# A change to a kernel

A Trainium2 kernel in Tile. Each change is traced through the code before it is run; then its result is given, and at the end why.

## The inputs

From the reference program:

~~~python
D_MODEL = 2048
BATCH = 1
SEQ = 512
DEPTH = 1
CTX_LEN = 256
GRID_W = 64
MIX_WIDTH = D_MODEL
MLSTM_HEAD_DIM = 128
MLSTM_HEADS = (MIX_WIDTH // 2) // MLSTM_HEAD_DIM
MLSTM_WIDTH = MLSTM_HEADS * MLSTM_HEAD_DIM
MLSTM_CHUNK = 128
DIFF_V_DIM = 128
DIFF_QK_DIM = DIFF_V_DIM // 2
DIFF_HEADS = (MIX_WIDTH - MLSTM_WIDTH) // DIFF_V_DIM
DIFF_WIDTH = DIFF_HEADS * DIFF_V_DIM
ROPE_FREQS = DIFF_QK_DIM // 4
ROPE_BASE = 10000.0
Q_BLOCK = 128
D_FF = 5632
CONV_W = 3
N_MOD = 6
EPS = 1e-6
OFF_MQ = 0
OFF_MK = MLSTM_WIDTH
OFF_MV = 2 * MLSTM_WIDTH
OFF_MO = 3 * MLSTM_WIDTH
OFF_MG = 4 * MLSTM_WIDTH
OFF_DQ = OFF_MG + 4 * MLSTM_HEADS
OFF_DK = OFF_DQ + DIFF_HEADS * 2 * DIFF_QK_DIM
OFF_DV = OFF_DK + DIFF_HEADS * 2 * DIFF_QK_DIM
IN_COLS = OFF_DV + DIFF_WIDTH
kernel_name = "hybrid_mlstm_diffattn_convffn_dit_block"
~~~

The reference program's inputs, by name, type and shape:

~~~text
x: float32 [1, 512, 2048]
c: float32 [1, 2048]
ctx: float32 [1, 256, 2048]
c_ctx: float32 [2048]
w_mod: float32 [1, 2048, 12288]
b_mod: float32 [1, 12288]
g_pre_mix: float32 [1, 2048]
g_post_mix: float32 [1, 2048]
w_in: float32 [1, 2048, 7200]
b_gate: float32 [1, 4, 8]
conv_qk_w: float32 [1, 3, 2048]
conv_qk_b: float32 [1, 2048]
g_mlstm: float32 [1, 1024]
lambda_q1: float32 [1, 64]
lambda_k1: float32 [1, 64]
lambda_q2: float32 [1, 64]
lambda_k2: float32 [1, 64]
g_diff: float32 [1, 128]
w_out: float32 [1, 2048, 2048]
g_pre_ffn: float32 [1, 2048]
g_post_ffn: float32 [1, 2048]
w_up: float32 [1, 2048, 11264]
conv_ffn_w: float32 [1, 3, 11264]
conv_ffn_b: float32 [1, 11264]
w_down: float32 [1, 5632, 2048]
~~~

## The kernel

This version passes the check below. Parts that the changes do not touch are left out, as marked.

~~~python
from contextlib import ExitStack
import concourse.bass as bass
import concourse.tile as tile
from concourse import mybir
F32 = mybir.dt.float32
F32R = mybir.dt.float32r
AF = mybir.ActivationFunctionType
ALU = mybir.AluOpType
AX = mybir.AxisListType
PSUM = bass.MemoryType.PSUM
DRAM = bass.MemoryType.DRAM
P = 128
D = 2048
KT = 16
TL = 512
TC = 256
TA = TL + TC
NH = 8
DFF = 5632
NFF = DFF // P
EPS = 1e-6
LAM_INIT = 0.8 - 0.6
QS = 64 ** -0.5
KS = 128 ** -0.5
MQ, MK, MV, MO, DQ, DK, DV = 0, 8, 16, 24, 32, 40, 48
MG = 56
FIRST = [MQ, MQ + 1, MQ + 2, MQ + 3, MO, MO + 1, MO + 2, MO + 3, DQ, DQ + 1, DQ + 2, DQ + 3]
BLOCKS = [1, 1, 2, 3, 3, 3, 3]
MIXG = [[0, 1, 2, 3], [8, 9, 10, 11], [4, 5, 12, 13], [6, 7, 14, 15]]
def _cols(layout):
    off = 0
    out = {}
    for n, w in layout:
        out[n] = (off, off + w)
        off += w
    return out, off
COLS, NCOLS = _cols([
# ... lines 38 to 40 left out
TABS, NTABS = _cols([
# ... lines 42 to 45 left out
class Prog:
    def __init__(self, tc, I, out):
        self.tc, self.nc, self.I, self.out = tc, tc.nc, I, out
        self.pin = False
        self.ntick = 0
        self.later = []
        self.queues = ([], [])
    def mm(self, *a, **k):
        return self.pe(self.nc.tensor.matmul(*a, **k))
    def tr(self, out, in_, ident):
        return self.pe(self.nc.tensor.transpose(out, in_, ident))
    def pe(self, ins):
        if self.pin:
            self.tc.keep_in_program_order(ins)
        return ins
    def tick(self):
        if not self.pin:
            return
        self.ntick += 1
        while self.later and self.later[0][0] <= self.ntick:
            self.later.pop(0)[1]()
        q = self.queues[self.ntick % 2]
        if q and next(q[0], True):
            q.pop(0)
    def defer(self, n, fn):
        if self.pin:
            self.later.append((self.ntick + n, fn))
        else:
            fn()
    def slot(self, name, dt=F32):
        return self.p_slot.tile([P, 512], dt, tag="slot", name=name)
    def load_w(self, src, n, act=False):
        his, los = [], []
        if act:
            bh, bl = self.act("wact"), self.act("wact")
            for j in range(n // 1024):
                raw = self.p_raw.tile([P, 1024], F32, tag="raw", name="raw")
                self.nc.sync.dma_start(raw, src[:, j * 1024:(j + 1) * 1024])
                js = slice(2 * j, 2 * j + 2)
                self.split(bh[:, js, :], bl[:, js, :], raw.rearrange("p (a b) -> p a b", a=2))
            his, los = ([t[:, j, :] for j in range(n // 512)] for t in (bh, bl))
            n = 0
        for j in range(n // 512):
            if j % 2 == 0:
                w = min(1024, n - j * 512)
                raw = self.p_raw.tile([P, 1024], F32, tag="raw", name="raw")
                self.nc.sync.dma_start(raw[:, :w], src[:, j * 512:j * 512 + w])
            hi = self.p_w.tile([P, 512], F32R, tag="whi", name="whi")
            lo = self.p_w.tile([P, 512], F32R, tag="wlo", name="wlo")
            self.split(hi, lo, raw[:, j % 2 * 512:(j % 2 + 1) * 512])
            his.append(hi)
            los.append(lo)
        def get(o, w):
            p, q = o // 512, o % 512
            return his[p][:, q:q + w], los[p][:, q:q + w]
        return get
    def wide_w(self):
        hi = self.p_x.tile([P, 1024], F32R, tag="vhi", name="vhi")
        lo = self.p_x.tile([P, 1024], F32R, tag="vlo", name="vlo")
        return hi, lo
    def act(self, name):
        return self.p_act.tile([P, 4, 512], F32R, tag="act", name=name)
    def split(self, hi, lo, src, keep=False):
        a = self.nc.scalar.copy(hi, src)
        b = self.nc.vector.tensor_tensor(lo, src, hi.bitcast(F32), ALU.subtract)
        if keep:
            self.tc.keep_in_program_order(a)
            self.tc.keep_in_program_order(b)
    def mm3(self, ps, whi, wlo, ahi, alo, start, stop, **k):
        mm = self.mm
        mm(ps, whi, ahi, start=start, stop=False, **k)
        mm(ps, whi, alo, start=False, stop=False, **k)
        mm(ps, wlo, ahi, start=False, stop=stop, **k)
    def setup(self, ctx):
        nc, tc, I = self.nc, self.tc, self.I
        e = ctx.enter_context
        self.p_c = e(tc.tile_pool(name="const", bufs=1))
        self.p_slot = e(tc.tile_pool(name="slots", bufs=30))
        self.p_act = e(tc.tile_pool(name="acts", bufs=8))
        self.p_raw = e(tc.tile_pool(name="raw", bufs=3))
        self.p_w = e(tc.tile_pool(name="w", bufs=4))
        self.p_s = e(tc.tile_pool(name="small", bufs=2))
        self.ps_mm = e(tc.tile_pool(name="ps_mm", bufs=2, space=PSUM))
        self.ps_cx = e(tc.tile_pool(name="ps_cx", bufs=1, space=PSUM))
        self.ps_big = e(tc.tile_pool(name="ps_big", bufs=1, space=PSUM))
        self.ps_sm = e(tc.tile_pool(name="ps_sm", bufs=3, space=PSUM))
        self.dram = e(tc.tile_pool(name="scr", bufs=1, space=DRAM))
        n = COLS["lam"][0]
        self.cols = self.p_c.tile([P, n], F32, name="cols")
        self.tabs = self.p_c.tile([P, NTABS], F32, name="tabs")
        nc.sync.dma_start(self.cols, I["cols"][:, :n])
        nc.sync.dma_start(self.tabs, I["tabs"])
        self.ident = self.T("ident")
        self.ones = self.T("ones")
        self.mhalf = self.p_c.tile([P, 8], F32, name="mhalf")
        nc.vector.memset(self.mhalf, -0.5)
    def C(self, n):
        a, b = COLS[n]
        return self.cols[:, a:b]
    def T(self, n):
        a, b = TABS[n]
        return self.tabs[:, a:b]
    def rstd(self, dst, ss, n, scale):
        nc = self.nc
        nc.vector.tensor_scalar(dst, ss, scale, EPS, ALU.mult, ALU.add)
        nc.gpsimd.tensor_tensor(dst, dst, self.mhalf[:, :n], ALU.pow)
    def rms_bcast(self, xs, w, name):
        nc = self.nc
        def tmp(n):
            return self.p_st.tile([P, 512], F32, tag=n, name=name + n, bufs=1 if n == "racc" else 2)
        acc = tmp("racc")
        for k in range(KT):
            if k == 0:
                nc.scalar.activation(acc[:, :w], xs[0], AF.Square)
            else:
                sq = tmp("rsq")
                nc.scalar.activation(sq[:, :w], xs[k], AF.Square)
                nc.vector.tensor_tensor(acc[:, :w], acc[:, :w], sq[:, :w], ALU.add)
        n = w // P
        pss = self.ps_sm.tile([P, 512], F32, tag="sm", name=name + "_ss")
        for j in range(n):
            self.mm(pss[:, j:j + 1], acc[:, j * P:(j + 1) * P], self.ones[:, 0:1], start=True, stop=True)
        r = self.p_s.tile([P, 4], F32, tag="r4", name=name + "_r")
        self.rstd(r[:, :n], pss[:, :n], n, 1.0 / D)
# ... lines 170 to 172 left out
        psb = self.ps_sm.tile([P, 512], F32, tag="sm", name=name + "_b")
        self.mm(psb[:, :w], self.ones, dg[:, :w], start=True, stop=True)
        rb = tmp("rrb")
        nc.scalar.copy(rb[:, :w], psb[:, :w])
        return rb
    def mod_a(self, kt):
        nc, I = self.nc, self.I
        ps = self.ps_big.tile([P, 1024], F32, tag="big", name="mod")
        for half in range(2):
            raw = self.p_mr.tile([P, 2048], F32, tag="mraw", name="mraw")
            nc.sync.dma_start(raw, I["wmA"][kt, :, half * 2048:(half + 1) * 2048])
            for j in range(8):
                kc = half * 8 + j
                q = kc % 4
                self.mm(ps[32 * q:32 * q + 32, :256], self.csil[:, kc, :], raw[:, j * 256:(j + 1) * 256],
                                 start=kc < 4, stop=kc >= 12, skip_group_check=True, tile_position=(0, 32 * q))
        res = self.p_st.tile([P, 256], F32, tag="mres", name="mres")
        nc.scalar.copy(res[:, :256], ps[:, :256])
        pc = self.ps_cx.tile([P, 512], F32, tag="cx", name="modc")
        self.mm(pc[:, 0:2], res[:, 0:128], self.T("sel"), start=True, stop=True)
        self.mm(pc[:, 2:4], res[:, 128:256], self.T("sel"), start=True, stop=True)
        a = self.C("bA")
        nc.vector.tensor_scalar(self.modc[:, kt, 0:2], pc[:, 0:2], a[:, 2 * kt:2 * kt + 1], None, ALU.add)
        nc.vector.tensor_scalar(self.modc[:, kt, 2:4], pc[:, 2:4], self.bA1[:, kt:kt + 1],
                                self.C("gpm")[:, kt:kt + 1], ALU.add, ALU.mult)
    def modulate_in(self, kt, which, x, rb, w, hi, lo):
        nc = self.nc
        s = self.modc[:, kt, 2 + which:3 + which]
        sh = self.modc[:, kt, which:which + 1]
        nc.vector.tensor_tensor(x, x, rb[:, :w], ALU.mult)
        nc.scalar.activation(hi, x, AF.Identity, bias=sh, scale=s)
        nc.vector.tensor_scalar(x, x, s, sh, ALU.mult, ALU.add)
        nc.vector.tensor_tensor(lo, x, hi.bitcast(F32), ALU.subtract)
    def modb_steps(self):
        nc, I = self.nc, self.I
        for q in range(4):
            for cc in range(4):
                acc = None
                for kg in range(8):
                    raw = self.f_tile("raw") if q == 3 else self.p_raw.tile([P, 1024], F32, tag="raw", name="raw")
                    nc.sync.dma_start(raw, I["wmB"][q, cc, kg // 2, :, kg % 2 * 1024:(kg % 2 + 1) * 1024])
                    yield
                    if acc is None:
                        acc = self.slot("macc")
                    for j in range(2):
                        kc = kg * 2 + j
                        c = self.c1[:, kc:kc + 1]
                        r = raw[:, j * 512:(j + 1) * 512]
                        if kc == 0:
                            ins = nc.vector.tensor_scalar(acc, r, c, None, ALU.mult)
                        else:
                            ins = nc.vector.scalar_tensor_tensor(acc, r, c, acc, ALU.mult, ALU.add)
                        self.tc.keep_in_program_order(ins)
                self.defer(12, lambda q=q, cc=cc, acc=acc: self.modb_cols(q, cc, acc))
                yield
    def modb_cols(self, q, cc, acc):
        nc = self.nc
        pc = self.ps_sm.tile([P, 512], F32, tag="sm", name="modr")
        for j in range(4):
            self.mm(pc[:, j:j + 1], acc[:, j * P:(j + 1) * P], self.ones[:, 0:1], start=True, stop=True)
        ks = slice(q * 16 + cc * 4, q * 16 + cc * 4 + 4)
        r = self.mcol[:, ks]
        nc.vector.tensor_tensor(r, pc[:, :4], self.C("bB")[:, ks], ALU.add)
        if q != 1:
            gs = slice((0, 0, 1, 2)[q] * 16 + cc * 4, (0, 0, 1, 2)[q] * 16 + cc * 4 + 4)
            nc.vector.scalar_tensor_tensor(r, r, 1.0 if q == 2 else 0.0, self.C("gB")[:, gs], ALU.add, ALU.mult)
        if q in (0, 3) and cc == 3:
            self.defer(6, lambda: self.modb_row(q))
    def modb_row(self, q):
        pc = self.ps_sm.tile([P, 512], F32, tag="sm", name="modr")
        self.tr(pc[:16, :P], self.mcol[:, q * 16:q * 16 + 16], self.ident)
        t = self.p_s.tile([16, P], F32, tag="mrow", name="mrow", bufs=1)
        self.nc.vector.tensor_copy(t, pc[:16, :P])
        self.nc.gpsimd.dma_start(self.gg_d[q // 3].rearrange("(a b) -> a b", b=P), t)
    def phase_in(self):
        nc, I = self.nc, self.I
        pc = self.p_c
        self.modc = pc.tile([P, KT, 4], F32, name="modc_sb")
        self.bA1 = pc.tile([P, KT], F32, name="bA1")
        self.c1 = pc.tile([P, KT], F32, name="c1")
        self.nlam = pc.tile([P, 1], F32, name="nlam")
        self.gg_d = self.dram.tile([2, D], F32, name="gg_d")
        self.mcol = pc.tile([P, 64], F32, name="mcol")
        lam = self.slot("lam")[:, :256]
        nc.sync.dma_start(lam, I["cols"][:, COLS["lam"][0]:])
        lam = lam.rearrange("p (a b) -> p a b", b=64)
        lt = self.slot("lt")[:, :128].rearrange("p (a b) -> p a b", b=64)
        l2 = self.p_s.tile([P, 2], F32, tag="l2", name="l2")
        nc.vector.tensor_tensor(lt, lam[:, 0::2, :], lam[:, 1::2, :], ALU.mult)
        nc.vector.reduce_sum(l2, lt, axis=AX.X)
        nc.scalar.activation(l2, l2, AF.Exp)
        nc.vector.tensor_tensor(self.nlam, l2[:, 1:2], l2[:, 0:1], ALU.subtract)
        nc.vector.tensor_scalar(self.nlam, self.nlam, -LAM_INIT, None, ALU.add)
        self.steps = self.modb_steps()
        self.nstep = 0
        self.mix = [None] * KT
        self.mix_d = self.dram.tile([KT, P, TL], F32, name="mix_d")
        self.acc_d = self.dram.tile([48, P, TL], F32, name="acc_d")
        self.acc = {}
        with self.tc.tile_pool(name="start", bufs=2) as self.p_st, \
                self.tc.tile_pool(name="mraw", bufs=4) as self.p_mr:
# ... lines 274 to 279 left out
        with self.tc.tile_pool(name="at1", bufs=1) as self.p_at1, \
                self.tc.tile_pool(name="cst", bufs=2) as self.p_cst, \
                self.tc.tile_pool(name="a3", bufs=14) as self.p_a3:
            self.attn_setup()
            self.pin = True
            self.gates_in(*self.proj(MG, True))
            self.queues[0].append(self.gates())
            for h in range(NH):
                if h >= 5:
                    for base in (MQ, MO, DQ):
                        self.lat_tile(base + h)
                elif h >= 1:
                    for base in (MQ, MO, DQ):
                        t = self.slot("accr")
                        nc.sync.dma_start(t, self.acc_d[base + h])
                        self.acc[base + h] = t
                hd = Head()
                self.diff_q(hd, h)
                self.diff_k(hd, h, *self.proj(DK + h, True))
                self.diff_v(hd, h, *self.proj(DV + h, True))
                self.queues[1].append(self.diff_rest(hd, h))
                self.mlstm_qo(hd, h)
                self.mlstm_k(hd, h, *self.proj(MK + h, True))
                self.mlstm_v(hd, h, *self.proj(MV + h, True))
                self.queues[0].append(self.mlstm_rest(hd, h))
            self.phase_out_1()
            while self.queues[0] or self.queues[1] or self.later:
                self.tick()
            self.pin = False
    def step(self, limit):
        if self.nstep < limit:
            self.nstep += 1
            next(self.steps, None)
    def lat_tile(self, m):
        ps, _ = self.proj(m, False)
        self.acc[m] = self.slot("acc")
        self.nc.scalar.copy(self.acc[m], ps)
    def spill(self, ms):
        for m in ms:
            self.nc.gpsimd.dma_start(self.acc_d[m], self.acc.pop(m))
    def startup(self):
        nc, I = self.nc, self.I
        self.csil = self.p_st.tile([P, KT, 32], F32, name="csil", bufs=1)
        c2 = self.C("c2").rearrange("p (k j) -> p k j", j=2)
        th = self.p_st.tile([P, KT, 2], F32, name="cth", bufs=1)
# ... lines 325 to 327 left out
        nc.vector.tensor_scalar(self.csil[:, :, 0:2], th, 0.5, None, ALU.mult)
        nc.vector.tensor_scalar(self.c1, th[:, :, 0], 0.5, None, ALU.mult)
        nc.vector.tensor_scalar(self.bA1, self.C("bA").rearrange("p (k j) -> p k j", j=2)[:, :, 1], 1.0, None, ALU.add)
        xs = []
        for k in range(KT):
            t = self.slot("xT")
            nc.sync.dma_start(t, I["xT"][k])
            xs.append(t)
        rb = self.rms_bcast(xs, TL, "rx")
        self.ah = [self.act("lhi") for _ in range(4)]
        self.al = [self.act("llo") for _ in range(4)]
        def prep(kt):
            self.mod_a(kt)
            hi, lo = self.hl(kt)
            self.modulate_in(kt, 0, xs[kt], rb, TL, hi, lo)
        prep(0)
        n = kt0 = woff = 0
        for b, nk in enumerate(BLOCKS):
            if b == 5:
                self.context_stats()
            for part in range(3):
# ... lines 349 to 351 left out
                k1 = kt0 + nk
                if b + 1 < len(BLOCKS) and part < BLOCKS[b + 1]:
                    prep(k1 + part)
                for j in range(4):
                    m = FIRST[part * 4 + j]
                    n += 1
                    if n % 5 < 2:
                        ps = self.ps_mm.tile([P, 512], F32, tag="mm", name="mm0")
                    else:
                        ps = self.ps_sm.tile([P, 512], F32, tag="sm", name="mm0")
                    for k2 in range(nk):
                        self.mm3(ps, *get((j * nk + k2) * P, P), *self.hl(kt0 + k2), k2 == 0, k2 == nk - 1)
                    if b == 0:
                        self.acc[m] = self.slot("acc")
                        nc.scalar.copy(self.acc[m], ps)
                    else:
                        nc.vector.tensor_tensor(self.acc[m], ps, self.acc[m], ALU.add)
            kt0 += nk
    def context_stats(self):
        nc, I = self.nc, self.I
        self.cxs = []
        for k in range(0, KT, 2):
            if k % 8 == 0:
                c4 = self.p_mr.tile([P, 2048], F32, tag="mraw", name="cT")
            t = c4[:, k % 8 * TC:(k % 8 + 2) * TC]
            nc.sync.dma_start(t.rearrange("p (k t) -> p k t", k=2), I["cT"][k // 2])
            self.cxs += [t[:, :TC], t[:, TC:]]
        self.rbc = self.rms_bcast(self.cxs, TC, "rc")
    def context(self):
        self.chl = []
        for kt in range(KT):
            t = self.slot("chl", F32R)
            self.modulate_in(kt, 1, self.cxs[kt], self.rbc, TC, t[:, :TC], t[:, TC:])
            self.chl.append(t)
    def hl(self, kt):
        return self.ah[kt // 4][:, kt % 4, :], self.al[kt // 4][:, kt % 4, :]
    def proj(self, m, with_ctx):
        get = self.load_w(self.I["w1"][m], 2048)
        psl = self.ps_mm.tile([P, 512], F32, tag="mm", name="mm")
        psc = None
        if with_ctx:
            psc = self.ps_cx.tile([P, 512], F32, tag="cx", name="cx")[:, :TC]
        for g in range(4):
            for kt in range(4 * g, 4 * g + 4):
                self.mm3(psl, *get(kt * P, P), *self.hl(kt), kt == 0, kt == KT - 1)
                if kt % 2 == 1:
                    self.tick()
            if with_ctx:
                for kt in range(4 * g, 4 * g + 4):
                    c = self.chl[kt]
                    self.mm3(psc, *get(kt * P, P), c[:, :TC], c[:, TC:], kt == 0, kt == KT - 1)
                self.tick()
            if g == 3 or g == 1 or g == 2 and with_ctx:
                self.step(108)
        return psl, psc
    def attn_setup(self):
        nc = self.nc
        pa = self.p_at1
        self.cos = self.slot("cos")
        self.sin = self.slot("sin")
        nc.gpsimd.dma_start(self.cos, self.I["rope"][0])
        nc.gpsimd.dma_start(self.sin, self.I["rope"][1])
        self.cw = pa.tile([P, 16, 4], F32, name="cw")
        c = self.C("cqk").rearrange("p (a b) -> p a b", b=4)
        nc.vector.tensor_scalar(self.cw[:, 0:8, :], c[:, 0:8, :], 0.5, None, ALU.mult)
        nc.vector.tensor_scalar(self.cw[:, 8:16, :], c[:, 8:16, :], 0.5 * KS, None, ALU.mult)
        self.gml = pa.tile([P, 8], F32, name="gml")
        nc.vector.tensor_scalar(self.gml, self.C("gml"), 0.5, None, ALU.mult)
        self.gdf = pa.tile([P, 1], F32, name="gdf")
        nc.vector.tensor_scalar(self.gdf, self.C("gdf"), 1.0 - LAM_INIT, None, ALU.mult)
    def gates_in(self, psl, psc):
        nc = self.nc
        bg = self.C("bg")
        self.gl, self.gc = self.slot("g_lat"), self.slot("g_ctx")[:, :TC]
        nc.scalar.activation(self.gl, psl, AF.Identity, bias=bg)
        nc.scalar.activation(self.gc, psc, AF.Identity, bias=bg)
    def gates(self):
        nc = self.nc
        R = 40
        pg = self.p_s
        gl, gc = self.gl, self.gc
        if True:
            def g(name):
                return self.p_a3.tile([R, TA], F32, tag="a3", name=name)
# ... lines 436 to 445 left out
            nc.scalar.activation(L_, L_, AF.Ln, bias=1.0)
            nc.vector.scalar_tensor_tensor(F_, F_, 0.0, L_, ALU.min, ALU.subtract)
            nc.vector.memset(L_, 1.0)
            nc.vector.memset(L_[0:8, 0:TA:P], 0.0)
# ... lines 450 to 453 left out
            nc.vector.tensor_tensor_scan(b_[32:40, ::-1], L_[32:40, ::-1], F_[32:40, ::-1], 0.0, ALU.mult, ALU.add)
            nc.vector.tensor_tensor(I_, I_, b_, ALU.subtract)
            nc.vector.memset(L_, 0.0)
            nc.vector.tensor_copy(L_[0:8, P:TA:P], b_[0:8, P - 1:TA - 1:P])
# ... lines 458 to 460 left out
            mp = pg.tile([R, 6], F32, name="g_mp")
            ml = pg.tile([R, 6], F32, name="g_ml")
            dl = pg.tile([R, 6], F32, name="g_dl")
# ... lines 464 to 468 left out
            nc.vector.tensor_copy(ml[32:40, :], M_[32:40, 0:TA:P])
            nc.vector.tensor_tensor(dl, mp, ml, ALU.subtract)
            def v3(t):
                return t.rearrange("r (c t) -> r c t", t=P)
            def bc(t):
                return t.unsqueeze(2).broadcast_to([R, 6, P])
            W_ = F_
            S_ = L_
            nc.vector.tensor_tensor(v3(W_), bc(mp), v3(M_), ALU.subtract)
            nc.scalar.activation(W_, W_, AF.Exp)
            nc.vector.tensor_tensor(v3(S_), v3(I_), bc(ml), ALU.subtract)
            nc.vector.tensor_scalar(S_[0:8, 0:P], S_[0:8, 0:P], dl[0:8, 1:2], None, ALU.add)
            nc.vector.tensor_scalar(S_[32:40, TA - P:TA], S_[32:40, TA - P:TA], dl[32:40, 4:5], None, ALU.add)
# ... lines 482 to 485 left out
            self.row_d = self.dram.tile([2, 2, NH, TL], F32, name="row_d")
            self.dec_d = self.dram.tile([2, NH, 6], F32, name="dec_d")
# ... lines 488 to 492 left out
            self.dec = self.p_at1.tile([P, 2, NH, 6], F32, name="dec")
            nc.gpsimd.dma_start(self.dec.rearrange("p a b c -> p (a b c)"),
                                self.dec_d.rearrange("a b c -> (a b c)").unsqueeze(0).broadcast_to([P, 96]))
            for _ in range(9):
                yield
            pa = self.p_at1
            self.acol = pa.tile([P, 6, 2, 8], F32, name="acol")
            self.wscol = pa.tile([P, 6, 2, 8], F32, name="wscol")
            self.flcol = pa.tile([P, 6, 2, 8], F32, name="flcol")
            for src, dst in ((I_, self.acol), (S_, self.wscol), (b_, self.flcol)):
                ps = self.ps_sm.tile([P, 512], F32, tag="sm", name="gt")
                for j in range(6):
                    self.tr(ps[:, j * R:(j + 1) * R], src[:, j * P:(j + 1) * P], self.ident[:R, :R])
                pv = ps[:, :6 * R].rearrange("p (a b) -> p a b", b=R)
                for d in range(2):
                    nc.scalar.copy(dst[:, :, d, :], pv[:, :, 32 * d:32 * d + 8])
                yield
    def conv3(self, dst, src, w, n):
        nc = self.nc
        nc.scalar.activation(dst, src, AF.Identity, bias=w[:, 3:4], scale=w[:, 1:2])
        nc.vector.scalar_tensor_tensor(dst[:, 1:n], src[:, 0:n - 1], w[:, 0:1], dst[:, 1:n], ALU.mult, ALU.add)
        nc.vector.scalar_tensor_tensor(dst[:, 0:n - 1], src[:, 1:n], w[:, 2:3], dst[:, 0:n - 1], ALU.mult, ALU.add)
    def mlstm_qo(self, hd, h):
        nc = self.nc
        q = self.slot("q")
        self.conv3(q, self.acc.pop(MQ + h), self.cw[:, h, :], TL)
        th = self.slot("qth")
        nc.scalar.activation(th, q, AF.Tanh)
        nc.vector.scalar_tensor_tensor(q, th, 1.0, q, ALU.add, ALU.mult)
        hd.q = q
        to = self.acc.pop(MO + h)
        nc.scalar.activation(to, to, AF.Tanh, scale=0.5)
        nc.vector.tensor_scalar(to, to, 1.0, self.gml[:, h:h + 1], ALU.add, ALU.mult)
        hd.to = to
    def mlstm_k(self, hd, h, psl, psc):
        nc = self.nc
        k = self.p_a3.tile([P, 774], F32, tag="a3", name="k")
        th = self.p_a3.tile([P, 774], F32, tag="a3", name="kth")
        w = self.cw[:, 8 + h, :]
        self.conv3(k[:, 0:TC], psc, w, TC)
        self.conv3(k[:, TC:TA], psl, w, TL)
        nc.scalar.activation(th[:, :TA], k[:, :TA], AF.Tanh, scale=1.0 / KS)
        nc.vector.scalar_tensor_tensor(k[:, :TA], th[:, :TA], 1.0, k[:, :TA], ALU.add, ALU.mult)
        hd.k = k
    def tr6(self, src, name):
        out = []
        for a, n in ((0, 4), (4, 2)):
            ps = self.ps_sm.tile([P, 512], F32, tag="sm", name=name)
            for j in range(n):
                self.tr(ps[:, j * P:(j + 1) * P], src[:, (a + j) * P:(a + j + 1) * P], self.ident)
            out.append((a, n, ps[:, :n * P].rearrange("p (c d) -> p c d", d=P)))
        return out
    def v_in(self, psl, psc):
        vt = self.p_a3.tile([P, 774], F32, tag="a3", name="vt")
        self.nc.scalar.copy(vt[:, 0:TC], psc)
        self.nc.scalar.copy(vt[:, TC:TA], psl)
        return vt
    def v_nat(self, vt, w):
        v = self.p_a3.tile([P, 6, 129], F32, tag="a3", name="v")
        for a, n, pv in self.tr6(vt, "vtp"):
            self.nc.scalar.copy(v[:, a:a + n, 0:P], pv)
        if w > P:
            self.nc.vector.memset(v[:, :, P:P + 1], 1.0)
        return v
    def mlstm_v(self, hd, h, psl, psc):
        hd.v = self.v_in(psl, psc)
    def mlstm_rest(self, hd, h):
# ... lines 560 to 580 left out
        for d in range(2):
            t = self.p_a3.tile([P, 774], F32, tag="a3", name="kw")
# ... lines 583 to 593 left out
        pss = self.ps_sm.tile([P, 512], F32, tag="sm", name="s")
# ... lines 595 to 600 left out
        C = [self.p_cst.tile([P, 4, 129], F32, tag="cst", name="cst") for _ in range(2)]
        ps = self.ps_sm.tile([P, 512], F32, tag="sm", name="st")
# ... lines 603 to 609 left out
        for d in range(2):
            blks = (2, 3, 4) if d == 0 else (5, 4, 3)
            ps = self.ps_sm.tile([P, 512], F32, tag="sm", name="st")
# ... lines 613 to 620 left out
        ss = self.p_s.tile([P, 4], F32, tag="hss", name="hss")
        for j in range(4):
            po = self.ps_sm.tile([P, 512], F32, tag="sm", name="o")
# ... lines 624 to 629 left out
            den = self.p_s.tile([P, 2], F32, tag="den", name="den")
            fl = self.p_s.tile([P, 2], F32, tag="fl", name="fl")
# ... lines 632 to 646 left out
        pt = self.ps_sm.tile([P, 512], F32, tag="sm", name="ht")
# ... lines 648 to 651 left out
        yield
    def rope(self, dst, src):
        nc = self.nc
        t = self.slot("rot")
        nc.vector.stream_shuffle(t, src, [i ^ 16 for i in range(32)])
        nc.vector.tensor_tensor(t, t, self.sin, ALU.mult)
        nc.vector.tensor_tensor(dst, src, self.cos, ALU.mult)
        nc.vector.tensor_tensor(dst, dst, t, ALU.add)
    def diff_q(self, hd, h):
        nc = self.nc
        q = self.acc.pop(DQ + h)
        self.rope(q, q)
        hd.dq = q
        hd.qa = [self.slot("qa", F32R) for _ in range(2)]
        for c in range(2):
            cs = slice(64 * c, 64 * c + 64)
            os = slice(64 - 64 * c, 128 - 64 * c)
            nc.scalar.copy(hd.qa[c][cs, :], q[cs, :])
            nc.scalar.copy(hd.qa[c][os, :], q[cs, :])
    def diff_k(self, hd, h, psl, psc):
        nc = self.nc
        k = self.p_a3.tile([P, 774], F32, tag="a3", name="dk")
        nc.scalar.copy(k[:, 0:TC], psc)
        nc.scalar.copy(k[:, TC:TA], psl)
        self.rope(k[:, TC:TA], k[:, TC:TA])
        hd.kb = [self.p_a3.tile([P, 774], F32R, tag="a3", name="kb") for _ in range(2)]
        for c in range(2):
            cs = slice(64 * c, 64 * c + 64)
            os = slice(64 - 64 * c, 128 - 64 * c)
            nc.scalar.copy(hd.kb[c][cs, :TA], k[cs, :TA])
            nc.vector.tensor_tensor(hd.kb[c][os, :TA], k[cs, :TA], hd.kb[c][cs, :TA].bitcast(F32), ALU.subtract)
    def diff_v(self, hd, h, psl, psc):
        hd.dv = self.v_in(psl, psc)
    def diff_rest(self, hd, h):
        nc = self.nc
        on = self.slot("on")
        ss = self.p_s.tile([P, 4], F32, tag="oss", name="oss")
        st = {}
        low = {}
        def lows(t, c):
            if t == 4:
                return
            cs = slice(64 * c, 64 * c + 64)
            ts = slice(t * P, (t + 1) * P)
            low[t, c] = self.p_s.tile([P, P], F32R, tag="ql", name="ql", bufs=3)
            for to in (cs, slice(64 - 64 * c, 128 - 64 * c)):
                nc.vector.tensor_tensor(low[t, c][to, :], hd.dq[cs, ts], hd.qa[c][cs, ts].bitcast(F32), ALU.subtract)
        def score(t, c):
            if c == 0:
                st[t] = ([], self.p_s.tile([P, 2], F32, tag="z", name="z", bufs=3),
                         self.p_s.tile([P, 2], F32, tag="mx", name="mx", bufs=3))
# ... lines 703 to 705 left out
            ps = self.ps_big.tile([P, 1024], F32, tag="big", name="sc")
            for ks in (slice(0, 512), slice(512, TA)):
                self.mm(ps[:, ks], hd.qa[c][:, ts], hd.kb[c][:, ks], start=True, stop=False)
                self.mm(ps[:, ks], ql, hd.kb[c][:, ks], start=False, stop=True)
            lows(t + c, 1 - c)
            nc.vector.reduce_max(mx[:, c:c + 1], ps[:, :TA], axis=AX.X)
            nc.vector.tensor_scalar(mx[:, c:c + 1], mx[:, c:c + 1], -QS, None, ALU.mult)
            p = self.p_a3.tile([P, 774], F32, tag="a3", name="p")
            nc.scalar.activation(p[:, :TA], ps[:, :TA], AF.Exp, bias=mx[:, c:c + 1], scale=QS, accum_out=z[:, c:c + 1])
            pr.append(p)
            if c == 1:
                rz = self.p_s.tile([P, 2], F32, tag="rz", name="rz", bufs=3)
                cf = self.p_s.tile([P, 1], F32, tag="cf", name="cf")
# ... lines 719 to 722 left out
        def ptr(t):
            p, rz = st[t]
            pT = self.p_a3.tile([P, 774], F32, tag="a3", name="pT")
            for a, n, pv in self.tr6(p, "pt"):
                nc.scalar.copy(pT[:, a * P:(a + n) * P].rearrange("p (c d) -> p c d", d=P), pv)
            st[t] = (pT, rz)
        def pv(t):
            pT, rz = st.pop(t)
            ts = slice(t * P, (t + 1) * P)
            po = self.ps_sm.tile([P, 512], F32, tag="sm", name="do")
            for j in range(6):
                self.mm(po[:, :P], pT[:, j * P:(j + 1) * P], v[:, j, 0:P], start=j == 0, stop=j == 5)
            nc.scalar.activation(on[:, ts], po[:, :P], AF.Copy, scale=rz[:, 0:1])
            nc.scalar.activation(self.junk(), on[:, ts], AF.Square, accum_out=ss[:, t:t + 1])
        lows(0, 0)
        yield
        score(0, 0)
        yield
        v = self.v_nat(hd.dv, P)
        yield
        score(0, 1)
        yield
        for t in range(1, 4):
            score(t, 0)
            yield
            ptr(t - 1)
            yield
            score(t, 1)
            yield
            pv(t - 1)
            yield
        ptr(3)
        yield
        pv(3)
        self.rstd(ss, ss, 4, 1.0 / P)
        o3 = on.rearrange("p (a b) -> p a b", b=P)
        nc.vector.tensor_tensor(o3, o3, ss.unsqueeze(2).broadcast_to([P, 4, P]), ALU.mult)
        yield
        yield
        pt = self.ps_sm.tile([P, 512], F32, tag="sm", name="ot")
        for j in range(4):
# ... lines 764 to 766 left out
        self.put_mix(8 + h, m)
        yield
    def put_mix(self, k, t):
        if k % 8 < 6:
            self.nc.gpsimd.dma_start(self.mix_d[k], t)
        else:
            self.mix[k] = t
    def junk(self):
        return self.p_s.tile([P, P], F32, tag="junk", name="junk", bufs=1)
    def get_mix(self, k):
        if self.mix[k] is None:
            self.mix[k] = self.slot("mixr")
            self.nc.sync.dma_start(self.mix[k], self.mix_d[k])
        return self.mix[k]
    def nat_unit(self, get, acts, tt, y, cc, first, pool, tag):
        nc = self.nc
        ts = slice(tt * P, (tt + 1) * P)
        ps = pool.tile([P, 512], F32, tag=tag, name="nat")
        for j in range(4):
            self.mm3b(ps, acts[0][j][:, ts], acts[1][j][:, ts], *get(j * 512, 512), j == 0, j == 3)
            if j % 2 == 1:
                self.tick()
        if first:
            y[tt][cc] = self.slot("y")
            nc.scalar.copy(y[tt][cc], ps)
        else:
            nc.vector.tensor_tensor(y[tt][cc], ps, y[tt][cc], ALU.add)
    def nat_group(self, wsrc, acts, y, first, pool, tag, down=False, mid=None):
        for cc in range(4):
            get = self.load_w(wsrc(cc), 2048, act=down and cc % 2 == 1)
            if down:
                self.step(144)
            if mid and cc == 2:
                mid()
            for tt in range(4):
                self.nat_unit(get, acts, tt, y, cc, first, pool, tag)
    def nat_last(self, wsrc, acts, y, pool, tag, n_act, each, post):
        gets = [self.load_w(wsrc(cc), 2048, act=cc < n_act) for cc in range(4)]
        for tt in range(4):
            for cc in range(4):
                self.nat_unit(gets[cc], acts, tt, y, cc, False, pool, tag)
                each(tt, cc)
            post(tt)
    def mm3b(self, ps, ahi, alo, whi, wlo, start, stop):
        mm = self.mm
        mm(ps, ahi, whi, start=start, stop=False)
        mm(ps, ahi, wlo, start=False, stop=False)
        mm(ps, alo, whi, start=False, stop=stop)
    def stat(self, ss, cc, t):
        self.nc.scalar.activation(self.junk5(), t, AF.Square, accum_out=ss[:, cc:cc + 1])
    def junk5(self):
        return self.slot("junk5")
    def stat_done(self, ss):
        r = self.p_s.tile([P, 1], F32, tag="rs1", name="rs1")
        self.nc.vector.reduce_sum(r, ss, axis=AX.X)
        self.rstd(r, r, 1, 1.0 / D)
        return r
    def load_row(self, g):
        out = []
        for cc in range(4):
            t = self.u_tile("row")
            self.nc.sync.dma_start(t, self.gg_d[g:g + 1, cc * 512:(cc + 1) * 512].broadcast_to([P, 512]))
            out.append(t)
        return out
    def u_tile(self, name):
        return self.p_x.tile([P, 512], F32, tag="u", name=name, bufs=4)
    def f_tile(self, name):
        return self.p_x.tile([P, 1024], F32, tag="F", name=name, bufs=5)
    def new_ss(self):
        return self.p_s.tile([P, 4], F32, tag="ss4", name="ss4", bufs=4)
    def mix_acts(self, g, keep=False):
        hi, lo = self.act("mhi"), self.act("mlo")
        for j, k in enumerate(MIXG[g]):
            self.split(hi[:, j, :], lo[:, j, :], self.get_mix(k), keep)
        return [hi[:, j, :] for j in range(4)], [lo[:, j, :] for j in range(4)]
    def phase_out_1(self):
        self.y = [[None] * 4 for _ in range(4)]
        acts = [self.mix_acts(0)]
        for g in range(3):
            if g < 2:
                for k in MIXG[g + 1]:
                    self.get_mix(k)
            self.nat_group(lambda cc: self.I["wo"][cc, g], acts[g], self.y, g == 0, self.ps_mm, "mm",
                           mid=(lambda: acts.append(self.mix_acts(g + 1, True))) if g < 2 else None)
    def phase_out(self):
        nc, I = self.nc, self.I
        y = self.y
        self.x1_d = self.dram.tile([4, P, D], F32, name="x1_d")
        rows = []
        acts = self.mix_acts(3)
        ssy = [self.new_ss() for _ in range(4)]
        def each(tt, cc):
            self.stat(ssy[tt], cc, y[tt][cc])
            nc.vector.tensor_tensor(y[tt][cc], y[tt][cc], rows[cc], ALU.mult)
        def post(tt):
            r = self.stat_done(ssy[tt])
            ss = self.p_s.tile([P, 4], F32, tag="ssx", name="ssx")
            xs = []
            for cc in range(4):
                cs = slice(cc * 512, (cc + 1) * 512)
                if cc % 2 == 0:
                    x2 = self.p_raw.tile([P, 1024], F32, tag="raw", name="xn")
                    nc.sync.dma_start(x2, I["xn"][tt, :, cc * 512:(cc + 2) * 512])
                xn = x2[:, cc % 2 * 512:(cc % 2 + 1) * 512]
                nc.vector.scalar_tensor_tensor(xn, y[tt][cc], r, xn, ALU.mult, ALU.add)
                self.stat(ss, cc, xn)
                nc.gpsimd.dma_start(self.x1_d[tt, :, cs], xn)
                xs.append(xn)
            r2 = self.stat_done(ss)
            for cc in range(4):
                if cc % 2:
                    nc.scalar.activation(y[tt][cc], xs[cc], AF.Copy, scale=r2)
                else:
                    nc.vector.tensor_scalar(y[tt][cc], xs[cc], r2, None, ALU.mult)
        rows += self.load_row(0)
        self.nat_last(lambda cc: I["wo"][cc, 3], acts, y, self.ps_mm, "mm", 3, each, post)
        self.fl = {}
        self.forms(0)
# ... lines 885 to 888 left out
        for tt in range(4):
# ... lines 890 to 892 left out
            for cc in (0, 2, 1, 3):
                if cc:
                    pt = self.ps_sm.tile([P, 512], F32, tag="sm", name="xt")
                else:
                    pt = self.ps_big.tile([P, 1024], F32, tag="big", name="xt")[:, :512]
# ... lines 898 to 901 left out
                elif cc < 2:
                    h2 = self.f_tile("hf")
                    h = h2[:, :512]
                else:
                    h = h2[:, 512:]
                hf[tt, cc] = h
# ... lines 908 to 912 left out
                if tt < 2:
                    self.put_form("A11" if cc < 2 else "A12", cc % 2, tt, h, True)
            if tt >= 2:
                self.sums(tt, hf)
            if tt == 2:
                self.early = [self.up_first(0)]
            if tt == 3:
                self.early.append(self.up_first(1))
    def put_form(self, n, c, tt, src, on_dve=False):
        nc = self.nc
        h3 = src.rearrange("p (a b) -> p a b", b=P)
        t0 = tt % 2 * P
        hi, lo = self.fm[n]
        if n[0] == "S":
            parts = [(h3, *(t.rearrange("p a (b t) -> p (a b) t", b=2)[:, 4 * c:4 * c + 4, t0:t0 + P]
                            for t in (hi, lo)))]
        else:
            parts = [(h3[:, 2 * q:2 * q + 2, :],
                      *(t[2 * c + q].rearrange("p (b t) -> p b t", b=2)[:, :, t0:t0 + P] for t in (hi, lo)))
                     for q in range(2)]
        for s, h, l in parts:
            if on_dve:
                nc.vector.tensor_copy(h, s)
            else:
                nc.scalar.copy(h, s)
            nc.vector.tensor_tensor(l, s, h.bitcast(F32), ALU.subtract)
    def sums(self, tt, hf):
        tt_ = self.nc.vector.tensor_tensor
        s1 = []
        for c in range(2):
            s = self.slot("s1")
            s1.append(s)
            tt_(s, hf[tt, c], hf[tt, c + 2], ALU.subtract)
            self.put_form("S1", c, tt, s, True)
        for c in range(2):
            tt_(s1[c], s1[c], hf[tt - 2, c], ALU.subtract)
            self.put_form("S2", c, tt, s1[c])
        for c in range(2):
            a = hf[tt, c]
            tt_(a, hf[tt - 2, c], a, ALU.subtract)
            self.put_form("S3", c, tt, a)
        for c in range(2):
# ... lines 955 to 958 left out
    def forms(self, f):
        nc = self.nc
        g, v = self.I["wu"][2 * f], self.I["wu"][2 * f + 1]
        out = []
        for b in (g[:, :1024], v[:, 1024:]):
            t = self.f_tile("F")
            nc.sync.dma_start(t, v[:, :1024])
            nc.gpsimd.dma_start(t, b, accum_op=ALU.add)
            out.append(t)
        self.fl[f] = out
    def raw_w(self, src):
        raw = self.p_raw.tile([P, 1024], F32, tag="raw", name="raw")
        self.nc.sync.dma_start(raw, src)
        return raw
    def weight(self, t):
        self.nwt += 1
        if self.nwt % 2:
            hi, lo = self.wide_w()
            self.split(hi, lo, t)
            return [(hi[:, i * P:(i + 1) * P], lo[:, i * P:(i + 1) * P]) for i in range(8)]
        out = []
        for q in range(2):
            hi = self.p_w.tile([P, 512], F32R, tag="whi", name="whi")
            lo = self.p_w.tile([P, 512], F32R, tag="wlo", name="wlo")
            self.split(hi, lo, t[:, q * 512:(q + 1) * 512])
            out += [(hi[:, i * P:(i + 1) * P], lo[:, i * P:(i + 1) * P]) for i in range(4)]
        return out
    def prod(self, ps, n, w, first):
        hi, lo = self.fm[n]
        for i in range(8):
            a, b = i // 2, slice(i % 2 * 256, i % 2 * 256 + 256)
            if n[0] == "S":
                h, l = hi[:, a, b], lo[:, a, b]
            else:
                h, l = hi[a][:, b], lo[a][:, b]
            self.mm3(ps, *w[i], h, l, first and i == 0, i == 7, skip_group_check=True)
    def up_ps(self, pool, tag):
        return pool.tile([P, 512], F32, tag=tag, name="up")[:, :256]
    def up_p1(self, f):
        b1 = self.up_ps(self.ps_mm, "mm")
        gate = self.slot("gate")
        self.prod(b1, "A11", self.weight(self.raw_w(self.I["wu"][2 * f, :, :1024])), True)
        self.nc.scalar.copy(gate[:, :256], b1)
        return b1, gate
    def up_p2(self, f, gate, r21):
        b3 = self.up_ps(self.ps_sm, "sm")
        self.prod(b3, "A12", self.weight(r21), True)
        self.nc.vector.tensor_tensor(gate[:, :256], b3, gate[:, :256], ALU.add)
    def up_first(self, f):
        b1, gate = self.up_p1(f)
        r21 = self.raw_w(self.I["wu"][2 * f, :, 1024:])
        self.up_p2(f, gate, r21)
        return b1, gate, r21
# ... lines 1012 to 1064 left out
    def phase_ffn(self):
        nc, I = self.nc, self.I
# ... lines 1067 to 1069 left out
        def each(tt, cc):
            self.stat(ssy[tt], cc, y[tt][cc])
            nc.vector.tensor_tensor(y[tt][cc], y[tt][cc], rows[cc], ALU.mult)
        def post(tt):
            r = self.stat_done(ssy[tt])
            for cc in range(4):
                x1 = self.slot("x1")
                cs = slice(cc * 512, (cc + 1) * 512)
                nc.sync.dma_start(x1, self.x1_d[tt, :, cs])
                nc.vector.scalar_tensor_tensor(x1, y[tt][cc], r, x1, ALU.mult, ALU.add)
                nc.sync.dma_start(self.out[tt, :, cs], x1)
        for f in range(NFF):
            self.up(f)
        NG = NFF // 4
# ... lines 1084 to 1093 left out
    def build(self):
        with ExitStack() as ctx:
            self.setup(ctx)
            self.phase_in()
            self.p_x = ctx.enter_context(self.tc.tile_pool(name="ext", bufs=2))
            self.nwt = 0
            self.g_d = self.dram.tile([NFF, P, TL], F32, name="g_d")
            self.cff = self.p_x.tile([P, 88 * 4], F32, name="cff", bufs=1)
            self.nc.sync.dma_start(self.cff, self.I["cff"])
            self.phase_out()
            self.phase_ffn()
def kernel(**inputs):
# ... lines 1106 to 1109 left out
    A = {k: np.asarray(v) for k, v in inputs.items()}
    con = np.ascontiguousarray
    def colt(v):
        return v.reshape(-1, P).T
# ... lines 1114 to 1145 left out
    def put(n, v):
        a, b = COLS[n]
        cols[:, a:b] = v.reshape(P, b - a)
# ... lines 1149 to 1182 left out
    rope = np.stack([np.tile(np.cos(ang).T, (2, 1)), np.tile((np.sin(ang) * sgn).T, (2, 1))])
    arrays["rope"] = con(rope.astype(f32))
    nc = bacc.Bacc("TRN2", target_bir_lowering=False, num_devices=1)
    I = {}
    arrays = {f"in_{k}": v for k, v in arrays.items()}
    for k, v in arrays.items():
        I[k[3:]] = nc.dram_tensor(k, v.shape, mybir.dt.from_np(v.dtype), kind="ExternalInput").ap()
    out = nc.dram_tensor("out_0_dram", (4, P, D), F32, kind="ExternalOutput").ap()
# ... lines 1191 to 1195 left out
~~~

## The check

Each version is built for the chip and then run in the instruction-level simulator with its race detector on. The run must end, and the outputs must be finite and agree with the reference within bounds. A version can fail by a data race, a semaphore race, a deadlock, NaN or inf, wrong values, a read of memory that it has not written, or a refusal by the build. The simulator fills memory that was never written with NaN and refuses most reads of bytes that still belong to an earlier tile. Tile gives a tile its slot at its first write; tiles of one tag take their slots in the order in which the code first writes them, while other ready work may be reordered; a deadlock over slots is found when the kernel is built.

## Change 1, to the kernel above

~~~diff
--- before.py
+++ after.py
@@ -105,12 +105,9 @@
         return hi, lo
     def act(self, name):
         return self.p_act.tile([P, 4, 512], F32R, tag="act", name=name)
-    def split(self, hi, lo, src, keep=False):
-        a = self.nc.scalar.copy(hi, src)
-        b = self.nc.vector.tensor_tensor(lo, src, hi.bitcast(F32), ALU.subtract)
-        if keep:
-            self.tc.keep_in_program_order(a)
-            self.tc.keep_in_program_order(b)
+    def split(self, hi, lo, src):
+        self.nc.scalar.copy(hi, src)
+        self.nc.vector.tensor_tensor(lo, src, hi.bitcast(F32), ALU.subtract)
     def mm3(self, ps, whi, wlo, ahi, alo, start, stop, **k):
         mm = self.mm
         mm(ps, whi, ahi, start=start, stop=False, **k)
@@ -207,22 +204,21 @@
         nc, I = self.nc, self.I
         for q in range(4):
             for cc in range(4):
-                acc = None
-                for kg in range(8):
-                    raw = self.f_tile("raw") if q == 3 else self.p_raw.tile([P, 1024], F32, tag="raw", name="raw")
-                    nc.sync.dma_start(raw, I["wmB"][q, cc, kg // 2, :, kg % 2 * 1024:(kg % 2 + 1) * 1024])
-                    yield
-                    if acc is None:
-                        acc = self.slot("macc")
-                    for j in range(2):
-                        kc = kg * 2 + j
+                acc = self.slot("macc")
+                for kg in range(4):
+                    for j in range(4):
+                        if j % 2 == 0:
+                            raw = self.p_raw.tile([P, 1024], F32, tag="raw", name="raw")
+                            nc.sync.dma_start(raw, I["wmB"][q, cc, kg, :, j * 512:(j + 2) * 512])
+                        kc = kg * 4 + j
                         c = self.c1[:, kc:kc + 1]
-                        r = raw[:, j * 512:(j + 1) * 512]
+                        r = raw[:, j % 2 * 512:(j % 2 + 1) * 512]
                         if kc == 0:
-                            ins = nc.vector.tensor_scalar(acc, r, c, None, ALU.mult)
+                            nc.vector.tensor_scalar(acc, r, c, None, ALU.mult)
                         else:
-                            ins = nc.vector.scalar_tensor_tensor(acc, r, c, acc, ALU.mult, ALU.add)
-                        self.tc.keep_in_program_order(ins)
+                            nc.vector.scalar_tensor_tensor(acc, r, c, acc, ALU.mult, ALU.add)
+                    if kg < 3:
+                        yield
                 self.defer(12, lambda q=q, cc=cc, acc=acc: self.modb_cols(q, cc, acc))
                 yield
     def modb_cols(self, q, cc, acc):
@@ -294,6 +290,8 @@
                         nc.sync.dma_start(t, self.acc_d[base + h])
                         self.acc[base + h] = t
                 hd = Head()
+                if 0 < h < 5:
+                    self.step(48)
                 self.diff_q(hd, h)
                 self.diff_k(hd, h, *self.proj(DK + h, True))
                 self.diff_v(hd, h, *self.proj(DV + h, True))
@@ -401,8 +399,7 @@
                     c = self.chl[kt]
                     self.mm3(psc, *get(kt * P, P), c[:, :TC], c[:, TC:], kt == 0, kt == KT - 1)
                 self.tick()
-            if g == 3 or g == 1 or g == 2 and with_ctx:
-                self.step(108)
+        self.step(48)
         return psl, psc
     def attn_setup(self):
         nc = self.nc
@@ -795,7 +792,8 @@
         for cc in range(4):
             get = self.load_w(wsrc(cc), 2048, act=down and cc % 2 == 1)
             if down:
-                self.step(144)
+                if cc % 2 == 0:
+                    self.step(64)
             if mid and cc == 2:
                 mid()
             for tt in range(4):
@@ -834,10 +832,10 @@
         return self.p_x.tile([P, 1024], F32, tag="F", name=name, bufs=5)
     def new_ss(self):
         return self.p_s.tile([P, 4], F32, tag="ss4", name="ss4", bufs=4)
-    def mix_acts(self, g, keep=False):
+    def mix_acts(self, g):
         hi, lo = self.act("mhi"), self.act("mlo")
         for j, k in enumerate(MIXG[g]):
-            self.split(hi[:, j, :], lo[:, j, :], self.get_mix(k), keep)
+            self.split(hi[:, j, :], lo[:, j, :], self.get_mix(k))
         return [hi[:, j, :] for j in range(4)], [lo[:, j, :] for j in range(4)]
     def phase_out_1(self):
         self.y = [[None] * 4 for _ in range(4)]
@@ -847,7 +845,7 @@
                 for k in MIXG[g + 1]:
                     self.get_mix(k)
             self.nat_group(lambda cc: self.I["wo"][cc, g], acts[g], self.y, g == 0, self.ps_mm, "mm",
-                           mid=(lambda: acts.append(self.mix_acts(g + 1, True))) if g < 2 else None)
+                           mid=(lambda: acts.append(self.mix_acts(g + 1))) if g < 2 else None)
     def phase_out(self):
         nc, I = self.nc, self.I
         y = self.y
~~~

### Trace

1. Hunks in the diff's order.
- `split`: loses `keep` and its two `keep_in_program_order` calls. It touches "act", "whi", "wlo", "vhi" and "vlo" tiles, among others.
- `modb_steps`: four yields per (q, cc) instead of nine. `macc` (tag "slot", 30 bufs) is taken in the unit's first step. `raw` always comes from `p_raw` (3 bufs), never from tag "F". The DVE accumulations are no longer kept in order.
- `phase_in`: an added `self.step(48)` before `diff_q` for h = 1..4.
- `proj`: one `step(48)` at its end instead of two or three `step(108)`.
- `nat_group`: `step(64)` at even cc instead of `step(144)` at every cc.
- `mix_acts` and `phase_out_1`: the `keep` argument is dropped.

2. Does any caller still pass `keep`? The only printed three-argument uses were in `mix_acts` and `phase_out_1`, and both are edited. Other `split` calls pass (hi, lo, src). The lambda reads `g` while its own loop trip is running. Names are consistent.

3. Are the weight columns right? `I["wmB"][q, cc, kg, :, j * 512:(j + 2) * 512]` at j = 0 gives 0:1024 and at j = 2 gives 1024:2048. The former form was `kg // 2`, `kg % 2 * 1024`, which covers the same blocks in the same order. Now kc = kg*4 + j: at kg 0, j 0 it is 0 (the `tensor_scalar` that initialises `acc`); at kg 2, j 1 it is 9, with the second half of raw; at kg 3, j 3 it is 15. Each `raw` half is written by the DMA just above its read. Operands are fp32 SBUF tiles and a [P,1] scalar, as before, so the arithmetic is unchanged.

4. Do all units finish? The first next runs kg 0, the second kg 1, the third kg 2; the fourth runs kg 3, skips the inner yield, calls `defer` and yields. That is four per unit: 12 units for q 0..2 take 48, all 16 take 64. Both limits fall exactly after a `defer`, so no unit is cut.

5. Are 48 calls actually made before `phase_out` reads q 1 and 2 from `mcol`? Printed calls: gates 1, four per head for eight heads 32, `lat_tile` for h = 5..7 gives 9, added steps 4. The sum is 46, short by two. However h = 4 reads `self.acc_d[base + h]`, and `FIRST` covers only +0..+3. `acc_d` is filled by `spill` from `self.acc`, and the printed producer for +4 is `lat_tile`, which calls `proj`. The call site lies in unprinted lines of `phase_in`, but three such tiles are needed. That makes 49 calls against 48 steps. The 48th step comes at MK of head 7, and the twelfth tick of MV of head 7 runs the deferred columns. The count closes, with one call to spare.

6. q = 3: 16 steps at two per down group need eight groups. The old code needed 36 steps at four per group, nine groups. The loop holding these calls is not printed, but any count that sufficed for nine now finishes at the eighth group's cc = 2. `pin` is False there, so `defer` runs at once and `gg_d[1]` is written no later than before.

7. Slots: does `macc` overflow the 30? With three prior steps, MG gives step 4, unit 0 done. DK0 to MV0 give steps 5 to 8, unit 1 done, its columns deferred 12 ticks to the end of DK1. At h = 1 the added step 9 takes unit 2's `macc` first. Live in program order at `diff_q(1)`: chl 16, cos and sin 2, accr 3, head 0's dq, two qa and `on` 4, its q and to 2, macc 2. That is 29. `rot` makes 30 and is dead before the qa writes; two new qa tiles then make 31. One too many.

8. Is that a deadlock? The second qa waits for a release. Only PE is pinned, and DK1's matmuls need neither new qa. `diff_rest(0)` made 12 advances during MK0 and MV0, through the t = 2 trip. Advance 13 comes at DK1's first tick, as 25 is odd: `score(3, 0)`, the last reader of head 0's `qa[0]`. Its `lows(3, 1)` is the last read of `dq`. Neither takes a new tile of tag "slot" in the printed lines; lines 703-705 are left out. Two slots come free there, before queue 0's first `mlstm_rest` advance at tick 2. The second qa then takes one, and the chain continues. The ACT copy for qa is merely late, so the wait has an exit.

9. Other heads: units 2 to 4 end at MK1, DV2 and DK3, with the columns firing at the next context projection's twelfth tick, before its end step. Unit 5 ends at the added step before `diff_q(4)`, with one `macc` live: 28 plus qa 2 is 30. Unit 6 ends at MV4; the first `lat_tile` of h = 5 has 8 ticks, so two `macc` overlap, at about 27 with the new acc. In head 7 the last `macc` overlaps `mlstm_qo(7)`: near 25. `mlstm_rest`'s unprinted slots remain uncounted, though the old code also carried a `macc` through most of these points.

10. `p_raw`: in a step, each raw is written and fully read before the next, one live at a time. `load_w`, just before it, has the same need from the same tag, so held `r21` tiles leave it no less room than `load_w` had. Tag "F" loses a user.

11. Removed ordering: does a dropped `keep_in_program_order` remove a needed wait? The accumulation is a chain through `acc`, a read and write Tile tracks, and semaphores come from those accesses. The "act" tiles of `mix_acts` take slots in code order, after the `lhi`/`llo` readers; four pairs of eight fit. Only freedom is added, on ACT and DVE.

12. PSUM: `modb_cols` still uses one "sm" tile with four closed single-matmul groups. Since nothing accumulates between them, `first_mm` clearing the bank's bits is harmless, in line with the PSUM page of the Trainium skill.

13. Weighing. No certain fault is found. The riskiest access is the first write of the second `qa` at head 1, one slot over in program order; it closes through `self.mm(ps[:, ks], hd.qa[c][:, ts], ...)` of `score(3, 0)` at DK1's first tick. The next risk is the hidden call count of step 5, closed by the need for acc_d[+4]. Forecast: the version should pass, with a slot deadlock as the main alternative.

Verdict before the run: it passes the check (chance of passing: 80 in 100).

### Result

The version passed the check. It also gave the right result on a Trainium2 chip.

## Why change 1 passed

A near version deadlocked:

~~~text
DeadlockException: Deadlock detected!
Tile fl_3581 (needed by I-3582, InstTensorCopy from kernel.py::638) is waiting for a slot of tag 'fl' (without tag= or offset=, a tile's tag is its name) of pool 'small' (bufs=2); all of that tag's slots are held by fl_3519, fl_3547.
Tile raw_3115 (needed by I-3116, InstDMACopy from kernel.py::215) is waiting for a slot of tag 'raw' (without tag= or offset=, a tile's tag is its name) of pool 'raw' (bufs=3); all of that tag's slots are held by raw_3099, raw_3101, raw_3113.
[cut]
~~~

From that version to this one (the hunks that bear on the fault; 3 others are left out):

~~~diff
--- before.py
+++ after.py
@@ -210,25 +207,19 @@
                 acc = self.slot("macc")
                 for kg in range(4):
-                    raws = []
-                    for j in range(2):
-                        raw = self.f_tile("raw") if q == 3 else self.p_raw.tile([P, 1024], F32, tag="raw", name="raw")
-                        nc.sync.dma_start(raw, I["wmB"][q, cc, kg, :, j * 1024:(j + 1) * 1024])
-                        raws.append(raw)
-                    self.defer(2, lambda q=q, cc=cc, kg=kg, acc=acc, raws=raws: self.modb_sum(q, cc, kg, acc, raws))
-                    yield
-    def modb_sum(self, q, cc, kg, acc, raws):
-        nc = self.nc
-        for j in range(4):
-            kc = kg * 4 + j
-            c = self.c1[:, kc:kc + 1]
-            r = raws[j // 2][:, j % 2 * 512:(j % 2 + 1) * 512]
-            if kc == 0:
-                ins = nc.vector.tensor_scalar(acc, r, c, None, ALU.mult)
-            else:
-                ins = nc.vector.scalar_tensor_tensor(acc, r, c, acc, ALU.mult, ALU.add)
-            if self.pin:
-                self.tc.keep_in_program_order(ins)
-        if kg == 3:
-            self.defer(12, lambda: self.modb_cols(q, cc, acc))
+                    for j in range(4):
+                        if j % 2 == 0:
+                            raw = self.p_raw.tile([P, 1024], F32, tag="raw", name="raw")
+                            nc.sync.dma_start(raw, I["wmB"][q, cc, kg, :, j * 512:(j + 2) * 512])
+                        kc = kg * 4 + j
+                        c = self.c1[:, kc:kc + 1]
+                        r = raw[:, j % 2 * 512:(j % 2 + 1) * 512]
+                        if kc == 0:
+                            nc.vector.tensor_scalar(acc, r, c, None, ALU.mult)
+                        else:
+                            nc.vector.scalar_tensor_tensor(acc, r, c, acc, ALU.mult, ALU.add)
+                    if kg < 3:
+                        yield
+                self.defer(12, lambda q=q, cc=cc, acc=acc: self.modb_cols(q, cc, acc))
+                yield
     def modb_cols(self, q, cc, acc):
         nc = self.nc
~~~

The easiest place to break was tag "raw" (`bufs=3`). The change puts two steps side by side: `proj`'s closing `self.step(48)` after MV, then the new `if 0 < h < 5: self.step(48)`, with no `tick` between them.

In this version each step is safe alone. `raw` is filled by the DMA, and its two halves are consumed by the `tensor_scalar` or `scalar_tensor_tensor` lines before the next `raw` is taken, so a slot's release depends on nothing later in program order.

The near version kept two tiles in `raws` and put their only readers behind `self.defer(2, ...)`. Two adjacent steps then put the first writes of four tiles ahead of either sum in the code. The message shows this: `raw_3115` waits while `raw_3099`, `raw_3101` and `raw_3113` hold the slots. The ten ids from 3103 to 3112 fit `v_in` (3), three accr loads (6) and a new `macc` (1), likely head 1.

Likely the deferred sums, kept in program order, stood behind matmuls whose weights needed later raw tiles; the `fl` wait is likely part of the same cycle. The message is cut, so the closing edge is not shown. The deciding rule, that one tag's tiles take slots in code order, comes from the check's description; the three holders come from the message.

The trace in hindsight. One slip was found, without effect on the verdict: step 2's "three-argument uses" is a miscount, since the old `split` call in `mix_acts` had four arguments and the `mix_acts` call in `phase_out_1` had two. Step 10 decided it: "each raw is written and fully read before the next" is exactly what the near version lacked, though the step did not name the two adjacent steps without a tick. Steps 7 and 8 raised the 31st "slot" tile, and step 13 ranked it as the main risk; the recount (29, plus two qa) and the thirteenth advance reaching `score(3, 0)` hold, and the clean build settles that doubt, as it does the uncounted slots of `mlstm_rest` in step 9. Step 5 rested on a `lat_tile` call in left-out lines: 46 printed calls plus an inferred 3 make 49. Step 6 rested on an unprinted loop. The pass agrees with both, and the id spacing fits the three early steps.

To carry over. When a generator's steps are moved or doubled up, count the tiles of each tag still awaiting a reader when two steps run with no tick between them; readers placed in the same step before the next allocation keep that count within `bufs`.
